# Hybrid attention, retention and convolution block with squared-ReLU feed-forward network

A Trainium2 kernel in Tile, and a series of changes to it. Each change is traced through the code, then its result is given.

The kernel sends a normalised input through convolution, differential attention and retention branches, merges the gated branches, and applies an output projection and a squared-ReLU feed-forward network. The float32 operands of most products are split into two float32r parts, and TensorE sums three products of the parts into a PSUM bank. Most of the later matrix products use a scheme of seven block products named in `ORDER`, run as a software pipeline under `tc.manual_schedule()`: loop step s evacuates step s - 1, multiplies step s, prepares step s + 2, runs the `work` list, loads step s + 3 and then runs the `fetch` list. Temporary tiles come from rings of fixed size in `RING`; the hidden blocks of `up_use` go to DRAM by stores on the GpSimd queue and return as operands through `turn_over` or `last_u`. In that loop each engine takes its own queue in code order, and the framework's semaphores order accesses to a tile across engines.

## The inputs

The reference program's inputs, by name, type and shape:

~~~text
x: float32 [1, 1024, 1024]
meta_tokens: float32 [16, 1024]
norm1_w: float32 [1, 1024]
w_in: float32 [1, 1024, 12288]
conv_w: float32 [1, 3, 1024]
diff_lambda: float32 [1, 4, 64]
diff_subln_w: float32 [1, 128]
w_branch: float32 [1, 3, 1024, 1024]
w_out: float32 [1, 1024, 1024]
norm2_w: float32 [1, 1024]
w_up: float32 [1, 1024, 4096]
w_down: float32 [1, 4096, 1024]
final_norm_w: float32 [1024]
~~~

## The kernel

This version passes the check below. Parts that the changes do not touch are left out, as marked.

~~~python
import math
from contextlib import ExitStack, nullcontext
import numpy as np
import concourse.bacc as bacc
import concourse.bass as bass
import concourse.tile as tile
from concourse import mybir
from concourse._compat import with_exitstack
from concourse.bass_utils import run_bass_kernel_spmd
F32 = mybir.dt.float32
F32R = mybir.dt.float32r
I32 = mybir.dt.int32
AF = mybir.ActivationFunctionType
ALU = mybir.AluOpType
P = 128
D = 1024
SEQ = 1024
META = 16
T = SEQ + META
KT = D // P
FF = 4 * D
EPS = 1e-6
NEG = -1e30
LAM_INIT = 0.8 - 0.6 * math.exp(-0.3 * 0)
RH = 4
DH = 8
G_RQ, G_RK, G_RV, G_RG = 0, 4, 8, 16
G_DQ, G_DK, G_DV = 24, 32, 40
G_CB, G_CC, G_CX, G_GATE = 48, 56, 64, 72
CH_ALL = ((0, 348), (348, 346), (694, 346))
CH_TOK = ((META, 512), (META + 512, 512))
CH_CONV = ((META - 2, 342), (META + 340, 342), (META + 682, 342))
V_N1, V_N2, V_FN, V_CONV, V_SUB = 0, 8, 16, 24, 48
R_GK, R_KD, R_KM, R_S, R_S2 = 0, 4, 8, 12, 16
C_Z, C_ID, C_MASK, C_RT = 0, T, T + P, T + 2 * P
C_W = T + 2 * P + 20
SLOTS = {"H": 16, "A": 6, "Q": 4, "B": 4, "S": 2, "C": 8, "t2": 7, "R": 1}
PSB = {"mm": 3, "s": 2, "t": 2, "o": 1}
TCK = dict(schedule_with_timeline_sim=True)
TURNS = ("mm", "s", "t", "mm", "s", "t", "mm")
LOE = (0, 1)
SQP = (2,)
SQL = 0
VL = 2
HP = 0
LAG = 1
POOLF = ((1, 2, 3, 5, 6, 7), (1, 3, 5, 7), (1, 5))
TAIL = ((0, 512), (512, 256), (768, 256))
ATT_WAITS = (0, 0, 1, 1, 1, 2, 2, 2, 1, 1, 2, 2)
RET_WAITS = (2, 1, 2, 1, 2, 1, 2, 1, 2)
def split_cols(n):
    k = max(1, -(-n // 512))
    out, c = [], 0
    for i in range(k):
        w = -(-(n - c) // (k - i))
        w += w % 2
        w = min(w, n - c)
        out.append((c, w))
        c += w
    return out
@with_exitstack
def trunk_kernel(ctx: ExitStack, tc, x, w_in, w_branch, w_out, w_up, w_down, w_down2, w_down3, vecs, lam_in, consts, y):
    nc = tc.nc
    PSUM = bass.MemoryType.PSUM
    mixers, gates = ExitStack(), ExitStack()
    cp = ctx.enter_context(tc.tile_pool(name="cp", bufs=1, side="left"))
    sm = mixers.enter_context(tc.tile_pool(name="sm", bufs=6, side="left"))
    ap = mixers.enter_context(tc.tile_pool(name="ap", bufs=1, side="left"))
    sp = mixers.enter_context(tc.tile_pool(name="sp", bufs=1, side="left"))
    xp = gates.enter_context(tc.tile_pool(name="xp", bufs=1, side="right"))
    wp = gates.enter_context(tc.tile_pool(name="wp", bufs=3, side="right"))
    ps = gates.enter_context(tc.tile_pool(name="ps", bufs=1, space=PSUM))
    dp = ctx.enter_context(tc.tile_pool(name="dp", bufs=1, space=bass.MemoryType.DRAM))
    uid = [0]
    def slot(tag, shape, dt=F32):
        uid[0] += 1
        return (xp if tag in ("H", "R", "t2") else sp).tile(shape, dt, tag=tag, bufs=SLOTS[tag], name=f"{tag}{uid[0]}")
    def bank(tag):
        uid[0] += 1
        return ps.tile([P, 512], F32, tag=tag, bufs=PSB[tag], name=f"p{tag}{uid[0]}")
    def small(shape, tag, dt=F32, bufs=4):
        uid[0] += 1
        return sm.tile(shape, dt, tag=tag, bufs=bufs, name=f"{tag}{uid[0]}")
    def dram(shape):
        uid[0] += 1
        return dp.tile(shape, F32, tag=f"d{uid[0]}", name=f"d{uid[0]}")
    v = nc.vector
    a = nc.scalar
    def f32(ap):
        return ap.bitcast(F32)
    cst = ap.tile([P, C_W], F32, name="cst")
    vec = cp.tile([P, 49], F32, name="vec")
    onesr = cp.tile([P, P], F32R, name="onesr")
    epst = cp.tile([P, 1], F32, name="epst")
    wsub = cp.tile([P, 1], F32, name="wsub")
    nlam = cp.tile([P, 1], F32, name="nlam")
    ma = [ap.tile([96, 256], F32R, name=f"ma{i}") for i in range(1)]
    vm = [ap.tile([96, P], F32R, name=f"vm{i}") for i in range(2)]
    ident = cst[:, C_ID:C_ID + P]
    mask = cst[:, C_MASK:C_MASK + P]
    zb = cst[:, C_Z:C_Z + T]
    def rt(col, h, n=P):
        return cst[0:n, C_RT + col + h:C_RT + col + h + 1]
    with tc.high_priority():
        a.preload_act_table_set("natural_log_exp_and_others")
    v.memset(epst, EPS)
    ones = f32(onesr)
    v.memset(ones, 1.0)
    for t in ma + vm:
        v.memset(f32(t), 0.0)
    def split(src, hi, lo, eng=None):
        a.copy(out=hi, in_=src)
        (eng or v).tensor_tensor(out=lo, in0=src, in1=f32(hi), op=ALU.subtract)
    HW = D // 2
    def weights(src, tag=None, lo_eng=nc.gpsimd):
        out = []
        with tc.high_priority():
            for z in range(2):
                uid[0] += 1
                raw = wp.tile([P, HW], F32, tag="raw", name=f"raw{uid[0]}")
                nc.sync.dma_start(out=raw, in_=src[:, z * HW:(z + 1) * HW])
                if tag is None:
                    hi = wp.tile([P, HW], F32R, tag="whi", name=f"whi{uid[0]}")
                    lo = wp.tile([P, HW], F32R, tag="wlo", name=f"wlo{uid[0]}")
                else:
                    both = slot(tag, [P, 2, HW], F32R)
                    hi, lo = both[:, 0], both[:, 1]
                split(raw, hi, lo, lo_eng)
                out.append((hi, lo))
        return out
    def kstep(pt, wt, xs, i, c0, w, start, stop):
        hi, lo = wt[i // 4]
        s = slice((i % 4) * P, (i % 4 + 1) * P)
        xh, xl = xs[i]
        nc.tensor.matmul(pt, lhsT=hi[:, s], rhs=xh[:, c0:c0 + w], start=start, stop=False)
        nc.tensor.matmul(pt, lhsT=hi[:, s], rhs=xl[:, c0:c0 + w], start=False, stop=False)
        nc.tensor.matmul(pt, lhsT=lo[:, s], rhs=xh[:, c0:c0 + w], start=False, stop=stop)
    turns = ["mm"]
    spin = [0]
    def next_bank():
        spin[0] += 1
        return bank(turns[spin[0] % len(turns)])
    def gemm(wt, xs, c0, w):
        pt = next_bank()[:, 0:w]
        n = len(xs)
        for i in range(n):
            kstep(pt, wt, xs, i, c0, w, i == 0, i == n - 1)
        return pt
    def gemm2(wt, xs):
        pts = [next_bank() for _ in range(2)]
        n = len(xs)
        for i in range(n):
            for j in range(2):
                kstep(pts[j], wt, xs, i, j * 512, 512, i == 0, i == n - 1)
        return pts
    def rstd_from(ssq, n, r, u):
        a.activation(out=r, in_=ssq, func=AF.Ln, scale=1.0 / n, bias=epst)
        a.activation(out=r, in_=r, func=AF.Exp, scale=-0.5)
        v.scalar_tensor_tensor(out=u, in0=ssq, scalar=n * EPS, in1=r, op0=ALU.add, op1=ALU.mult)
        v.scalar_tensor_tensor(out=u, in0=u, scalar=-0.5 / n, in1=r, op0=ALU.mult, op1=ALU.mult)
        v.scalar_tensor_tensor(out=r, in0=u, scalar=1.5, in1=r, op0=ALU.add, op1=ALU.mult)
        return r
    def split_scaled(src, scale, hi, lo):
        a.activation(out=hi, in_=src, func=AF.Copy, scale=scale)
        v.scalar_tensor_tensor(out=lo, in0=src, scalar=scale, in1=f32(hi), op0=ALU.mult, op1=ALU.subtract)
    xr = [slot("C", [P, T]) for _ in range(KT)]
    def load_x(ks):
        with tc.high_priority():
            for k in ks:
                nc.sync.dma_start(out=xr[k], in_=x[:, k, :])
    H = [(slot("H", [P, T], F32R), slot("H", [P, T], F32R)) for _ in range(KT)]
    R = slot("R", [P, T])
    def first_groups(g0, g1):
        load_x(range(0, 1))
        with tc.high_priority():
            nc.sync.dma_start(out=vec, in_=vecs)
        wts = [weights(w_in[g0], lo_eng=nc.vector if LOE[0] else nc.gpsimd)]
        load_x(range(1, 3))
# ... lines 179 to 181 left out
        def step(j, i):
            for (c0, w), pt in zip(CH_ALL, pts[j]):
                kstep(pt[:, 0:w], wts[j], H, i, c0, w, i == 0, i == KT - 1)
        def squares(k):
            a.activation(out=xr[k], in_=xr[k], func=AF.Square)
            if 0 < k < KT - 1:
                (nc.gpsimd if k in SQP else v).tensor_tensor(out=xr[0], in0=xr[0], in1=xr[k], op=ALU.add)
# ... lines 189 to 207 left out
    def scaled(out, pt, c0, w):
        v.tensor_tensor(out=out, in0=pt, in1=R[:, c0:c0 + w], op=ALU.mult)
    def lambdas():
        lamt = slot("t2", [P, 320])
        nc.sync.dma_start(out=lamt[:, 0:256], in_=lam_in)
        lp = lamt[:, 256:320]
        ls = small([P, 4], "ls", bufs=1)
        for i in range(2):
            v.tensor_tensor(out=lp, in0=lamt[:, i * 128:i * 128 + 64], in1=lamt[:, i * 128 + 64:i * 128 + 128], op=ALU.mult)
            v.tensor_reduce(out=ls[:, i:i + 1], in_=lp, axis=mybir.AxisListType.X, op=ALU.add)
        a.activation(out=ls[:, 2:4], in_=ls[:, 0:2], func=AF.Exp)
        v.tensor_tensor(out=nlam, in0=ls[:, 3:4], in1=ls[:, 2:3], op=ALU.subtract)
        v.tensor_scalar(out=nlam, in0=nlam, scalar1=-LAM_INIT, scalar2=None, op0=ALU.add)
        v.tensor_scalar(out=wsub, in0=vec[:, V_SUB:V_SUB + 1], scalar1=1.0 - LAM_INIT, scalar2=None, op0=ALU.mult)
    dT, cT, rT = (dram([P, KT, SEQ]) for _ in range(3))
    def meta_stack(dst, src, first, scale=None):
        n = src.shape[-1]
        hi_rows = (0, 64) if first else (0, 32)
# ... lines 226 to 236 left out
    def transpose_pairs(src, ncol, each):
        for half in range(2):
            tp = bank("t")
            for i in range(4):
                c0 = META + (half * 4 + i) * P
                nc.tensor.transpose(tp[:, i * P:(i + 1) * P], src[:, c0:c0 + P], ident)
            each(half, tp)
# ... lines 244 to 292 left out
    def diff_attn(h, ops):
# ... lines 294 to 297 left out
        def logits(b, m, st):
# ... lines 299 to 323 left out
            return pt
        def combine(p0, p1, st):
            rs = small([P, 2], "rs")
            v.reciprocal(out=rs, in_=st)
            v.tensor_scalar(out=p1, in0=p1, scalar1=rs[:, 1:2], scalar2=nlam, op0=ALU.mult, op1=ALU.mult)
            v.scalar_tensor_tensor(out=p0, in0=p0, scalar=rs[:, 0:1], in1=p1, op0=ALU.mult, op1=ALU.add)
# ... lines 330 to 360 left out
        def subnorm(g):
            oc = o32[:, g * 256:(g + 1) * 256]
            wk = slot("t2", [P, 2, 256])
            sq = slot("t2", [P, 2, 256], F32R)
            a.activation(out=wk[:, 0], in_=oc, func=AF.Square)
            split(wk[:, 0], sq[:, 0], sq[:, 1])
            ssq = bank("t")[:, 0:256]
            nc.tensor.matmul(ssq, lhsT=onesr, rhs=sq[:, 0], start=True, stop=False)
            nc.tensor.matmul(ssq, lhsT=onesr, rhs=sq[:, 1], start=False, stop=True)
            r = rstd_from(ssq, P, wk[:, 0], wk[:, 1])
            v.scalar_tensor_tensor(out=oc, in0=oc, scalar=wsub, in1=r, op0=ALU.mult, op1=ALU.mult)
# ... lines 372 to 443 left out
            def put_v(i, tp):
                split(tp.rearrange("p (c v) -> p c v", v=P), vt[i][0][:, :, z * P:(z + 1) * P], vt[i][1][:, :, z * P:(z + 1) * P])
# ... lines 446 to 474 left out
    def mm3(out, l, r, start, stop):
        nc.tensor.matmul(out, lhsT=l[0], rhs=r[0], start=start, stop=False)
        nc.tensor.matmul(out, lhsT=l[0], rhs=r[1], start=False, stop=False)
        nc.tensor.matmul(out, lhsT=l[1], rhs=r[0], start=False, stop=stop)
# ... lines 479 to 484 left out
        def put_k(i, tp):
            c = slice(i * 512, i * 512 + 512)
            a.activation(out=kth[:, c], in_=tp, func=AF.Copy, scale=rt(R_KD, h))
            v.scalar_tensor_tensor(out=ktl[:, c], in0=tp, scalar=rt(R_KD, h), in1=f32(kth[:, c]),
                                   op0=ALU.mult, op1=ALU.subtract)
# ... lines 490 to 516 left out
        def turn(c, ysb):
            tp = bank("t")
            for z in range(2):
                for j in range(2):
                    nc.tensor.transpose(tp[:, (2 * z + j) * P:(2 * z + j + 1) * P], ysb[:, j, z * P:(z + 1) * P], ident)
            for z in range(2):
                a.copy(out=yt[z][:, c * P:(c + 2) * P], in_=tp[:, z * 256:z * 256 + 256])
# ... lines 524 to 570 left out
    def chain(*gens):
        for g in gens:
            yield from g
    def weave(core, fill):
        for n in core:
            for _ in range(n):
                next(fill, None)
        for _ in fill:
            pass
# ... lines 580 to 588 left out
    for h in range(RH):
        for t in late:
            t()
        late.clear()
        ops = box.pop(0)
        yt = []
        fill = []
        if prev is not None:
            fill.append(ret_gate(h - 1, prev))
        if h + 1 < RH:
# ... lines 599 to 605 left out
    pa = ctx.enter_context(tc.tile_pool(name="pa", side="left", **reuse))
    mp = ctx.enter_context(tc.tile_pool(name="mp", side="left", **reuse))
    RING = {"raw": 10, "w": 5, "t": 6, "g": 3, "k": 2, "X": 16}
    def half(i):
        return slice(i * 512, (i + 1) * 512)
    def temp(tag, shape, dt=F32):
        uid[0] += 1
        return (mp if tag in ("raw", "w") else mq).tile(shape, dt, tag=tag, bufs=RING[tag], name=f"{tag}{uid[0]}")
    def opnd(first, shape):
        uid[0] += 1
        pool, n = (pa, 8) if first else (pb, 6)
        return pool.tile(shape, F32R, tag="op", bufs=n, name=f"op{uid[0]}")
    ORDER = ("B11", "B21", "T1", "B22", "T2", "T3", "T4")
    PLAIN = {"B11": (0, 0), "B21": (1, 0), "B22": (1, 1)}
    BR = ((2, cT), (1, dT), (0, rT))
    GD = {br: dram([P, KT, SEQ]) for br, _ in BR}
    READY = ORDER[:5]
    TD = {br: {n: dram([P, 2, 4, 512] if n in READY else [P, 4, 512]) for n in ORDER} for br, _ in BR}
    def ready(br, k, n, src):
        w = temp("w", [P, 2, 512], F32R)
        split(src, w[:, 0], w[:, 1])
        nc.gpsimd.dma_start(out=TD[br][n][:, :, k], in_=f32(w))
    def branch_sums(br, k):
        src = dict(BR)[br]
        b = {}
        for z in range(2):
            for j in range(2):
                b[z, j] = temp("raw", [P, 512])
                nc.sync.dma_start(out=b[z, j], in_=src[:, 4 * z + k, half(j)])
        for n, zj in PLAIN.items():
            ready(br, k, n, b[zj])
        t1 = temp("raw", [P, 512])
        v.tensor_tensor(out=t1, in0=b[0, 1], in1=b[0, 0], op=ALU.subtract)
        t3, t2, t4 = b[1, 1], b[0, 0], b[1, 0]
        v.tensor_tensor(out=t3, in0=t3, in1=b[0, 1], op=ALU.subtract)
        v.tensor_tensor(out=t2, in0=t2, in1=t3, op=ALU.add)
        v.tensor_tensor(out=t4, in0=t4, in1=t2, op=ALU.subtract)
        for n, t in (("T3", t3), ("T4", t4)):
            nc.gpsimd.dma_start(out=TD[br][n][:, k], in_=t)
        ready(br, k, "T1", t1)
        ready(br, k, "T2", t2)
    turns[:] = TURNS
    last_sig = None
    SET = {}
    sums_todo = [(br, k) for br, _ in BR for k in range(4)]
    for n, (br, f) in enumerate((br, f) for br, _ in BR for f in range(KT)):
        wt = weights(w_in[G_GATE + br * KT + f], lo_eng=v)
        for c0, w in CH_TOK:
            pt = gemm(wt, H, c0, w)
            gt = slot("t2", [P, 512])
            scaled(gt, pt, c0, w)
            last_sig = a.activation(out=gt, in_=gt, func=AF.Sigmoid)
            nc.gpsimd.dma_start(out=GD[br][:, f, c0 - META:c0 - META + w], in_=gt)
        if n % 2 == 1:
            branch_sums(*sums_todo.pop(0))
        if 10 <= n < 18 and n % 2 == 0:
            name = ORDER[(n - 10) // 2]
            SET[name] = [opnd(True, [P, 4, 512]) for _ in range(2)]
            for z in range(2):
                nc.sync.dma_start(out=f32(SET[name][z]), in_=TD[2][name][:, z])
    gates.close()
    pb = ctx.enter_context(tc.tile_pool(name="pb", side="right", **reuse))
    mq = ctx.enter_context(tc.tile_pool(name="mq", side="right", **reuse))
    p8 = ctx.enter_context(tc.tile_pool(name="p8", space=PSUM, **reuse))
    def acc_bank():
        uid[0] += 1
        return p8.tile([P, 512], F32, tag="b", bufs=8, name=f"pb{uid[0]}")
    LP, LL = 2, 3
    steps = []
    work = {}
    fetch = {}
    soon = {}
    def at(table, s, fn):
        table.setdefault(s, []).append(fn)
    class Quad:
        def __init__(self, srcs, nk, B, use, pre=False):
            self.srcs, self.nk, self.B, self.use, self.pre = srcs, nk, B, use, pre
            self.A = [[None, None] for _ in range(7)]
            self.raw = {}
            self.kept = {}
        def fill(self, i):
            for p in range(2):
                t = temp("raw", [P, 512])[:, 0:self.nk * P]
                nc.sync.dma_start(out=t, in_=self.srcs[p][i])
                self.raw[p, i] = t
        def load(self, i):
            if i < 2:
                self.fill(i)
            if i == 2:
                for z in ((0, 1, 2, 3) if self.pre else (2, 3)):
                    self.fill(z)
        def op(self, i, p, src):
            w = temp("w", [P, 2, 512], F32R)[:, :, 0:self.nk * P]
            split(src, w[:, 0], w[:, 1])
            self.A[i][p] = (w[:, 0], w[:, 1])
        def prep(self, i, half):
            r = self.raw
            comb = lambda d, x0, x1, o: v.tensor_tensor(out=d, in0=x0, in1=x1, op=o)
            for p in range(2) if half == 0 else ():
                if i == 2:
                    s1 = r[p, 4] = temp("raw", [P, 512])[:, 0:self.nk * P]
                    comb(s1, r[p, 2], r[p, 3], ALU.add)
                elif i == 3:
                    comb(r[p, 4], r[p, 4], r[p, 0], ALU.subtract)
                    comb(r[p, 1], r[p, 1], r[p, 4], ALU.subtract)
                elif i == 5:
                    comb(r[p, 0], r[p, 0], r[p, 2], ALU.subtract)
            self.op(i, half, r[half, (0, 1, 4, 1, 4, 0, 3)[i]])
        def pe(self, i, p):
            if i == 0:
                self.kept["ch", p] = acc_bank()
            if i == 1 or i == 2:
                self.kept["pt", p] = acc_bank()
            pt = self.kept["pt" if i in (1, 2, 3) else "ch", p]
            more = i >= 3
            w, b, nk = self.A[i][p], self.B[ORDER[i]], self.nk
            for k in range(nk):
                s = slice(k * P, (k + 1) * P)
                first = k == 0 and not more
                nc.tensor.matmul(pt, lhsT=w[0][:, s], rhs=b[0][:, k], start=first, stop=False, skip_group_check=True)
                nc.tensor.matmul(pt, lhsT=w[0][:, s], rhs=b[1][:, k], start=False, stop=False, skip_group_check=True)
                nc.tensor.matmul(pt, lhsT=w[1][:, s], rhs=b[0][:, k], start=False, stop=k == nk - 1, skip_group_check=True)
        def keep(self, pt):
            t = temp("t", [P, 512])
            a.copy(out=t, in_=pt)
            return t
        def copy(self, i, p):
            K = self.kept
            if i == 2:
                K["p5", p] = self.keep(K["pt", p])
            elif i == 4:
                K["u2", p] = self.keep(K["ch", p])
            elif i == 5:
                self.add(K["ch", p], K["p5", p])
        def add(self, pt, sb):
            v.tensor_tensor(out=sb, in0=pt, in1=sb, op=ALU.add)
        def evac(self, i, p):
            K = self.kept
            if i == 0:
                K["p1", p] = self.keep(K["ch", p])
            elif i == 1:
                self.add(K["pt", p], K["p1", p])
                self.use(p, 0, 0, K["p1", p])
            elif i == 4:
                self.add(K["pt", p], K["u2", p])
                self.use(p, 0, 1, K["u2", p])
            elif i == 5:
                self.use(p, 1, 1, K["p5", p])
            elif i == 6:
                self.use(p, 1, 0, K["ch", p])
    def open_op(B, name, nk, left):
        if nk == 4:
            B[name] = (opnd(left, [P, 4, 512]), opnd(left, [P, 4, 512]))
        else:
            both = opnd(left, [P, 2, 2, 512])
            B[name] = (both[:, 0], both[:, 1])
    G = nc.gpsimd
    def turn_over(L, B, nk, source, in_parts, left_names):
        def load(name, z):
            if z == 0:
                open_op(B, name, nk, name in left_names)
            G.dma_start(out=f32(B[name][z]), in_=source(name)[:, z])
        whole = []
        for i, name in enumerate(ORDER):
            if name in in_parts:
                for z in range(2):
                    at(fetch, L + i + 1 + z, lambda name=name, z=z: load(name, z))
            else:
                at(fetch, L + i + 1, lambda name=name: whole_load(name))
                whole += [(name, k) for k in range(nk)]
        def whole_load(name):
            open_op(B, name, nk, name in left_names)
            G.dma_start(out=f32(B[name][1]), in_=source(name))
        def split_op(name, k):
            oh, ol = B[name]
            split(f32(ol[:, k]), oh[:, k], ol[:, k])
        n0 = 7 - len(whole) // nk
        for n, (name, k) in enumerate(whole):
            at(work, L + n0 + 3 + n // 3 * (1 if nk == 4 else 2), lambda name=name, k=k: split_op(name, k))
    def product_step(q, i):
        steps.append((lambda: q.load(i), lambda p: q.prep(i, p), lambda p: q.pe(i, p), lambda p: q.evac(i, p), lambda p: q.copy(i, p)))
    def pairs_of(w, quad):
        return [[w[2 * p + r][:, half(z)] for r in range(2) for z in range(2)] for p in (2 * quad, 2 * quad + 1)]
    M = {}
    FIRST = ORDER[:4]
    SETS = {2: SET, 1: {}, 0: {}}
    for n, (br, _) in enumerate(BR):
        for quad in range(2):
            L = len(steps)
            gt = {}
            def gate_load(r, j, br=br, quad=quad, gt=gt):
                for p in range(2):
                    gt[p, r, j] = temp("g", [P, 512])
                    nc.sync.dma_start(out=gt[p, r, j], in_=GD[br][:, 4 * quad + 2 * p + r, half(j)])
            def use(p, r, j, src, br=br, quad=quad, gt=gt):
                f = 4 * quad + 2 * p + r
                g = gt[p, r, j]
                if br == 2:
                    M[f, j] = temp("X", [P, 512])
                    v.tensor_tensor(out=M[f, j], in0=src, in1=g, op=ALU.mult)
                else:
                    v.tensor_tensor(out=g, in0=src, in1=g, op=ALU.mult)
                    v.tensor_tensor(out=M[f, j], in0=M[f, j], in1=g, op=ALU.add)
            for s, (r, j) in ((-1, (0, 0)), (2, (0, 1)), (4, (1, 1)), (5, (1, 0))):
                at(fetch, L + s, lambda r=r, j=j, fn=gate_load: fn(r, j))
            q = Quad(pairs_of(w_branch[br * KT:(br + 1) * KT], quad), 4, SETS[br], use)
            for i in range(7):
                product_step(q, i)
        if n < 2:
            nxt = BR[n + 1][0]
            turn_over(L, SETS[nxt], 4, lambda name, nxt=nxt: TD[nxt][name], READY, FIRST)
    def last_load(name):
        open_op(SET, name, 4, False)
        if name in READY:
            for z in range(2):
                G.dma_start(out=f32(SET[name][z]), in_=TD[2][name][:, z])
        else:
            G.dma_start(out=f32(SET[name][1]), in_=TD[2][name])
    def last_split(name):
        oh, ol = SET[name]
        for k in range(4):
            split(f32(ol[:, k]), oh[:, k], ol[:, k])
    for i, name in enumerate(ORDER[4:]):
        at(fetch, i, lambda name=name: last_load(name))
        if name not in READY:
            at(work, 2 + i, lambda name=name: last_split(name))
    MO = {}
    KO = (0, 1, 2, 3, 4, 6, 5, 7)
    def merged(f, js):
        if f not in MO:
            MO[f] = opnd(True, [P, 2, SEQ])
        for j in js:
            split(M[f, j], MO[f][:, 0, half(j)], MO[f][:, 1, half(j)])
    for s, todo in ((3, ((0, (0, 1)), (1, (0, 1)))), (4, ((2, (0, 1)), (3, (0, 1)))), (5, ((4, (0,)), (6, (0,)))),
                    (8, ((4, (1,)), (6, (1,)))), (9, ((5, (1,)), (7, (1,))))):
        for f, js in todo:
            at(work, L + s, lambda f=f, js=js: merged(f, js))
    at(soon, L + 7, lambda: [merged(f, (0,)) for f in (5, 7)])
    S0 = len(steps)
    X2 = {}
    xd = dram([P, KT, SEQ])
    xin, sq, acc, R2 = {}, {}, {}, {}
    class Out:
        def __init__(self, j, f):
            self.j, self.f = j, f
            self.w = []
        def load(self):
            self.raw = [temp("raw", [P, 512]) for _ in range(2)]
            for z in range(2):
                nc.sync.dma_start(out=self.raw[z], in_=w_out[self.f][:, half(z)])
        def load_x(self):
            self.x = temp("g", [P, 512])
            nc.sync.dma_start(out=self.x, in_=x[:, self.f, META + self.j * 512:META + self.j * 512 + 512])
        def prep(self, z):
            w = temp("w", [P, 2, 512], F32R)
            split(self.raw[z], w[:, 0], w[:, 1])
            self.w.append(w)
        def pe(self, p):
            if p == 0:
                self.pt = acc_bank()
            for n in range(4 * p, 4 * p + 4):
                k = KO[n]
                wt, s = self.w[k // 4], slice(k % 4 * P, k % 4 * P + P)
                mh, ml = MO[k][:, 0, half(self.j)], MO[k][:, 1, half(self.j)]
                nc.tensor.matmul(self.pt, lhsT=wt[:, 0, s], rhs=mh, start=n == 0, stop=False)
                nc.tensor.matmul(self.pt, lhsT=wt[:, 0, s], rhs=ml, start=False, stop=False)
                nc.tensor.matmul(self.pt, lhsT=wt[:, 1, s], rhs=mh, start=False, stop=n == 7)
        def evac(self, p):
            if p == 0:
                return
            f, j = self.f, self.j
            xc = X2[f, j] = temp("X", [P, 512])
            v.tensor_tensor(out=xc, in0=self.pt, in1=self.x, op=ALU.add)
            if f == 0:
                acc[j] = temp("k", [P, 512])
                a.activation(out=acc[j], in_=xc, func=AF.Square)
            else:
                sq[j] = temp("t", [P, 512])
                a.activation(out=sq[j], in_=xc, func=AF.Square)
                if f < KT - 1:
                    v.tensor_tensor(out=acc[j], in0=acc[j], in1=sq[j], op=ALU.add)
        def store(self):
            G.dma_start(out=xd[:, self.f, half(self.j)], in_=X2[self.f, self.j])
    for j in range(2):
        for f in range(KT):
            o = Out(j, f)
            s = len(steps)
            at(fetch, s - 2, o.load_x)
            at(fetch, s + 1, o.store)
            steps.append((o.load, o.prep, o.pe, o.evac, lambda p: None))
    def token_scale(j):
        ssq = acc_bank()
        nc.tensor.matmul(ssq, lhsT=ones, rhs=acc[j], start=True, stop=False)
        nc.tensor.matmul(ssq, lhsT=ones, rhs=sq[j], start=False, stop=True)
        R2[j] = rstd_from(ssq, D, temp("k", [P, 512]), temp("t", [P, 512]))
    US = {}
    U_LEFT = ORDER[3:]
    def blk(z, j, k):
        return X2[4 * z + k, j]
    def normalise(z, j, k):
        xc = blk(z, j, k)
        f = 4 * z + k
        v.scalar_tensor_tensor(out=xc, in0=xc, scalar=vec[:, V_N2 + f:V_N2 + f + 1], in1=R2[j], op0=ALU.mult, op1=ALU.mult)
    def up_ops(name, src, ks):
        if name not in US:
            open_op(US, name, 4, name in U_LEFT)
        for k in ks:
            split(blk(*src, k), US[name][0][:, k], US[name][1][:, k])
    def up_plain(name, ks):
        for k in ks:
            normalise(*PLAIN[name], k)
        up_ops(name, PLAIN[name], ks)
    def differ(dst, x0, x1, ks=range(4)):
        for k in ks:
            v.tensor_tensor(out=blk(*dst, k), in0=blk(*x0, k), in1=blk(*x1, k), op=ALU.subtract)
    def up_t1(ks):
        for k in ks:
            normalise(0, 1, k)
        differ((0, 1), (0, 1), (0, 0), ks)
        up_ops("T1", (0, 1), ks)
    E0 = len(steps)
    mid = {S0 + 9: lambda: token_scale(0), E0: lambda: token_scale(1)}
    for n, name in enumerate(ORDER[:2]):
        for z in range(2):
            at(work, S0 + 10 + 2 * n + z, lambda name=name, z=z: up_plain(name, (2 * z, 2 * z + 1)))
    def up_norm(name):
        for k in range(4):
            normalise(*PLAIN[name], k)
    for n, fn in ((1, lambda: up_t1((0, 1))), (2, lambda: up_t1((2, 3))), (3, lambda: up_norm("B22")),
                  (4, lambda: up_ops("B22", (1, 1), range(4))), (5, lambda: differ((1, 1), (1, 1), (0, 1))),
                  (6, lambda: up_ops("T2", (1, 1), range(4))), (6, lambda: differ((0, 0), (1, 1), (0, 0))),
                  (7, lambda: up_ops("T3", (0, 0), range(4))), (7, lambda: differ((1, 0), (1, 0), (1, 1))),
                  (8, lambda: up_ops("T4", (1, 0), range(4)))):
        at(work, E0 + n, fn)
    BLOCKS = ((0, 4), (4, 4), (8, 4), (12, 2))
    U_READY = ("B11", "B21")
    UD = [{name: dram([P, 2, n, 512] if name in U_READY else [P, n, 512]) for name in ORDER} for _, n in BLOCKS]
    UL = [dram([P, SEQ]) for _ in range(4)]
    FIRST_U = ["g", "g", "g", "k"]
    now = [0]
    def up_use(pair):
        U = {}
        def put(dst, src):
            at(fetch, now[0] + 1, lambda: G.dma_start(out=dst, in_=src))
        def store(name, *src):
            for b, (p0, n) in enumerate(BLOCKS):
                if p0 <= pair < p0 + n:
                    if len(src) == 1:
                        put(UD[b][name][:, pair - p0], src[0])
                    else:
                        for z in range(2):
                            put(UD[b][name][:, z, pair - p0], src[z])
        def use(p, r, j, src):
            if pair in (4, 5) and (r, j) == (0, 0):
                u = src
            else:
                u = temp(FIRST_U[pair] if pair < 4 and (r, j) == (0, 0) else "X", [P, 512])
            U[r, j] = u
            a.activation(out=u, in_=src, func=AF.Relu)
            a.activation(out=u, in_=u, func=AF.Square)
            if pair >= 14:
                put(UL[2 * (pair - 14) + r][:, half(j)], u)
                return
            if (r, j) == (1, 1):
                store("B22", u)
            if (r, j) == (1, 0):
                at(work, now[0] + 3 + 3 * p, sums)
        def sums():
            t3, t2, t4 = (temp("X", [P, 512]) for _ in range(3))
            v.tensor_tensor(out=t3, in0=U[1, 1], in1=U[0, 1], op=ALU.subtract)
            v.tensor_tensor(out=t2, in0=t3, in1=U[0, 0], op=ALU.add)
            v.tensor_tensor(out=U[0, 1], in0=U[0, 1], in1=U[0, 0], op=ALU.subtract)
            v.tensor_tensor(out=t4, in0=U[1, 0], in1=t2, op=ALU.subtract)
            for name, t in (("T1", U[0, 1]), ("T3", t3), ("T2", t2), ("T4", t4)):
                store(name, t)
            for name in U_READY:
                u, h = U[PLAIN[name]], temp("X", [P, 512])
                split(u, h.bitcast(F32R), u.bitcast(F32R))
                store(name, h, u)
        return use
    ups = []
    for q in range(8):
        uses = [up_use(p) for p in (2 * q, 2 * q + 1)]
        ups.append(Quad(pairs_of(w_up, q), 4, US, lambda p, r, j, src, uses=uses: uses[p](p, r, j, src), pre=q < 3))
    for q, i in [(q, i) for q in range(3) for i in range(2)] + [(q, i) for q in range(3) for i in range(2, 7)] + \
            [(q, i) for q in range(3, 8) for i in range(7)]:
        product_step(ups[q], i)
    DS = [{} for _ in BLOCKS]
    D0 = len(steps)
    XR = {}
    def load_res(p, r, j):
        XR[2 * p + r, j] = temp("X", [P, 512])
        nc.sync.dma_start(out=XR[2 * p + r, j], in_=xd[:, 2 * p + r, half(j)])
    for quad in range(2):
        for s, (r, j) in ((-2, (0, 0)), (-1, (1, 1)), (0, (0, 1)), (2, (1, 0))):
            for p in range(2):
                at(fetch, D0 + 7 * quad + s, lambda p=2 * quad + p, r=r, j=j: load_res(p, r, j))
    def down_use(p, r, j, src):
        xc = XR[2 * p + r, j]
        v.tensor_tensor(out=xc, in0=src, in1=xc, op=ALU.add)
    for b, (p0, nk) in enumerate(BLOCKS):
        turn_over(len(steps) - 7, DS[b], nk, lambda name, b=b: UD[b][name], U_READY, U_LEFT)
        for quad in range(2):
            srcs = []
            for fp in (2 * quad, 2 * quad + 1):
                w = w_down[4 * b + fp] if nk == 4 else w_down2[fp]
                srcs.append([w[:, (2 * r + z) * nk * P:(2 * r + z + 1) * nk * P] for r in range(2) for z in range(2)])
            q = Quad(srcs, nk, DS[b], lambda p, r, j, src, quad=quad: down_use(2 * quad + p, r, j, src))
            for i in range(7):
                product_step(q, i)
    us, wts = [], []
    def last_u(j):
        both = opnd(True, [P, 2, SEQ])
        G.dma_start(out=f32(both[:, 1]), in_=UL[j])
        us.append((both[:, 0], both[:, 1]))
    def last_u_split(j):
        for i in range(2):
            split(f32(us[j][1][:, half(i)]), us[j][0][:, half(i)], us[j][1][:, half(i)])
    def last_w(fp):
        w = opnd(False, [P, 2, 2, HW])
        pair = []
        for z in range(2):
            raw = temp("raw", [P, HW])
            nc.sync.dma_start(out=raw, in_=w_down3[fp][:, z * HW:(z + 1) * HW])
            split(raw, w[:, z, 0], w[:, z, 1])
            pair.append((w[:, z, 0], w[:, z, 1]))
        wts.append(pair)
    N = len(steps)
    for j in range(4):
        at(fetch, N - 12 + j, lambda j=j: last_u(j))
        at(work, N - 9 + 2 * j, lambda j=j: last_u_split(j))
        at(work, (N - 8 + 2 * j) if j < 3 else N, lambda j=j: last_w(j))
    with tc.issue_after(getattr(last_sig, "ins", last_sig)):
        a.preload_act_table_set("natural_log_exp_and_others")
    with tc.manual_schedule():
        for s in range(-LL, N + 2):
            now[0] = s
            if 0 < s <= N:
                steps[s - 1][4](1)
                steps[s - 1][3](0)
                steps[s - 1][3](1)
            for fn in soon.get(s, ()):
                fn()
            if 0 <= s < N:
                steps[s][2](0)
                if s in mid:
                    mid[s]()
                steps[s][2](1)
            if 0 <= s + LP < N:
                steps[s + LP][1](0)
            if 0 <= s < N:
                steps[s][4](0)
            if 0 <= s + LP < N:
                steps[s + LP][1](1)
            for fn in work.get(s, ()):
                fn()
            if 0 <= s + LL < N:
                steps[s + LL][0]()
            for fn in fetch.get(s, ()):
                fn()
    def last_down(c0, w):
        acc = None
        j, c = c0 // 512, slice(c0 % 512, c0 % 512 + w)
        for f in range(KT):
            pt = acc_bank()[:, 0:w]
            for i in range(4):
                kstep(pt, [wts[f // 2][f % 2]], us, i, c0, w, i == 0, i == 3)
            xc = XR[f, j][:, c]
            v.tensor_tensor(out=xc, in0=pt, in1=xc, op=ALU.add)
            sq = temp("t", [P, w])
            a.activation(out=sq, in_=xc, func=AF.Square)
            if f == 0:
# ... lines 1078 to 1082 left out
        ssq = acc_bank()[:, 0:w]
        nc.tensor.matmul(ssq, lhsT=ones, rhs=acc, start=True, stop=False)
        nc.tensor.matmul(ssq, lhsT=ones, rhs=sq, start=False, stop=True)
        r = rstd_from(ssq, D, temp("t", [P, w]), temp("t", [P, w]))
        n = 2
        for k2 in range(KT // n):
            ot = f32(opnd(False, [P, n, w]))
            for k in range(n):
                eng = nc.gpsimd if (n * k2 + k) % 8 in POOLF[TAIL.index((c0, w))] else v
                eng.tensor_tensor(out=ot[:, k], in0=XR[n * k2 + k, j][:, c], in1=r, op=ALU.mult)
            nc.sync.dma_start(out=y[:, n * k2:n * k2 + n, c0:c0 + w], in_=ot)
            yield
    pieces = [last_down(c0, w) for c0, w in TAIL]
    for _ in range(KT):
        next(pieces[0])
    for done, cur in zip(pieces, pieces[1:]):
        for f in range(KT):
            next(cur)
            if f >= LAG:
                next(done, None)
        for _ in done:
            pass
    for _ in pieces[-1]:
# ... lines 1106 to 1124 left out
def tile_cols(w):
    k, n = w.shape
    return np.ascontiguousarray(w.reshape(k // P, P, n // P, P).transpose(2, 1, 0, 3)).reshape(n // P, P, k)
def kernel(x, meta_tokens, norm1_w, w_in, conv_w, diff_lambda, diff_subln_w, w_branch, w_out,
# ... lines 1129 to 1154 left out
    aps = [nc.dram_tensor(k, t.shape, F32, kind="ExternalInput").ap() for k, t in arrays.items()]
    out = nc.dram_tensor("y", (P, KT, SEQ), F32, kind="ExternalOutput").ap()
# ... lines 1157 to 1162 left out
~~~

## The check

Each version is built for the chip and then run in the instruction-level simulator with its race detector on. The run must end, and the outputs must be finite and agree with the reference within bounds. A version can fail by a data race (a PSUM bank conflict among them), a semaphore race, a deadlock, NaN or inf, wrong values, a read of memory that it has not written, or a refusal by the build. The simulator fills memory that was never written with NaN and refuses most reads of bytes that still belong to an earlier tile. Tile gives a tile its slot at its first write; tiles of one tag take their slots in the order in which the code first writes them, while other ready work may be reordered; a deadlock over slots is found when the kernel is built.

## Change 1, to the kernel above

~~~diff
--- before.py
+++ after.py
@@ -997,7 +997,7 @@
         XR[2 * p + r, j] = temp("X", [P, 512])
         nc.sync.dma_start(out=XR[2 * p + r, j], in_=xd[:, 2 * p + r, half(j)])
     for quad in range(2):
-        for s, (r, j) in ((-2, (0, 0)), (-1, (1, 1)), (0, (0, 1)), (2, (1, 0))):
+        for s, (r, j) in ((0, (0, 0)), (2, (0, 1)), (3, (1, 1)), (4, (1, 0))):
             for p in range(2):
                 at(fetch, D0 + 7 * quad + s, lambda p=2 * quad + p, r=r, j=j: load_res(p, r, j))
     def down_use(p, r, j, src):
~~~

The change moves the `load_res` fetches of the residual blocks into `XR` to later steps and loads `(0, 1)` ahead of `(1, 1)`. Two things are to be checked: whether every `XR` tile is loaded before `down_use` reads it, and whether each takes an `"X"` slot whose earlier tile has its last read, including stores queued by `put`, ahead of that load in the schedule.

The branches take 42 steps, `Out` 16 and `ups` 56, so `D0` is 114. For `quad` 0 the fetches fall in steps 114, 116, 117 and 118. `evac` of products 1, 4, 5 and 6 calls `down_use` for `(0, 0)`, `(0, 1)`, `(1, 1)` and `(1, 0)` in steps 116, 119, 120 and 121, and `quad` 1 is seven steps later on both sides. Each load stands two or three steps ahead of its read, and `xd` is fully stored by step 58.

After the work list of step 113, pair 13 holds eight `"X"` tiles: three of `U`, `t3`, `t2`, `t4` and two `h`, since `U[1, 1]` is last read for `t3`. Pairs 14 and 15 hold four. The fetches of step 113 store two of these, and step 114 adds two for `(1, 0)`, which makes 12; the first two `XR` tiles make 14. The stores of steps 114 and 115 release 12. No other `"X"` tile follows, so the remaining 14 loads end at exactly 16 slots.

Verdict: it passes the check.

Result: the version passed the check.

## Change 2, on top of change 1

~~~diff
--- before.py
+++ after.py
@@ -112,13 +112,14 @@
         a.copy(out=hi, in_=src)
         (eng or v).tensor_tensor(out=lo, in0=src, in1=f32(hi), op=ALU.subtract)
     HW = D // 2
+    last_load = [None]
     def weights(src, tag=None, lo_eng=nc.gpsimd):
         out = []
         with tc.high_priority():
             for z in range(2):
                 uid[0] += 1
                 raw = wp.tile([P, HW], F32, tag="raw", name=f"raw{uid[0]}")
-                nc.sync.dma_start(out=raw, in_=src[:, z * HW:(z + 1) * HW])
+                last_load[0] = nc.sync.dma_start(out=raw, in_=src[:, z * HW:(z + 1) * HW])
                 if tag is None:
                     hi = wp.tile([P, HW], F32R, tag="whi", name=f"whi{uid[0]}")
                     lo = wp.tile([P, HW], F32R, tag="wlo", name=f"wlo{uid[0]}")
@@ -939,22 +940,30 @@
         at(work, E0 + n, fn)
     BLOCKS = ((0, 4), (4, 4), (8, 4), (12, 2))
     U_READY = ("B11", "B21")
-    UD = [{name: dram([P, 2, n, 512] if name in U_READY else [P, n, 512]) for name in ORDER} for _, n in BLOCKS]
-    UL = [dram([P, SEQ]) for _ in range(4)]
+    U_PARTS = [U_READY if n == 4 else ORDER for _, n in BLOCKS]
+    UD = [{name: dram([P, 2, n, 512] if name in U_PARTS[b] else [P, n, 512]) for name in ORDER} for b, (_, n) in enumerate(BLOCKS)]
+    UL = [dram([P, 2, SEQ]) for _ in range(4)]
     FIRST_U = ["g", "g", "g", "k"]
     now = [0]
+    spare = [0]
+    def pick_h():
+        spare[0] += 1
+        return "gggkk"[spare[0] % 5]
     def up_use(pair):
         U = {}
         def put(dst, src):
             at(fetch, now[0] + 1, lambda: G.dma_start(out=dst, in_=src))
-        def store(name, *src):
-            for b, (p0, n) in enumerate(BLOCKS):
-                if p0 <= pair < p0 + n:
-                    if len(src) == 1:
-                        put(UD[b][name][:, pair - p0], src[0])
-                    else:
-                        for z in range(2):
-                            put(UD[b][name][:, z, pair - p0], src[z])
+        b = min(pair // 4, 3)
+        def in_parts(u, dst):
+            h = temp(pick_h() if pair >= 12 else "X", [P, 512])
+            split(u, h.bitcast(F32R), u.bitcast(F32R))
+            put(dst(0), h)
+            put(dst(1), u)
+        def store(name, u):
+            if name in U_PARTS[b]:
+                in_parts(u, lambda z: UD[b][name][:, z, pair - 4 * b])
+            else:
+                put(UD[b][name][:, pair - 4 * b], u)
         def use(p, r, j, src):
             if pair in (4, 5) and (r, j) == (0, 0):
                 u = src
@@ -964,31 +973,32 @@
             a.activation(out=u, in_=src, func=AF.Relu)
             a.activation(out=u, in_=u, func=AF.Square)
             if pair >= 14:
-                put(UL[2 * (pair - 14) + r][:, half(j)], u)
+                at(work, now[0] + 1, lambda: in_parts(u, lambda z: UL[2 * (pair - 14) + r][:, z, half(j)]))
                 return
-            if (r, j) == (1, 1):
+            if (r, j) == (1, 1) and "B22" not in U_PARTS[b]:
                 store("B22", u)
             if (r, j) == (1, 0):
-                at(work, now[0] + 3 + 3 * p, sums)
+                at(work, now[0] + 3 + (2 if pair in (10, 11) else 3) * p, sums)
         def sums():
             t3, t2, t4 = (temp("X", [P, 512]) for _ in range(3))
             v.tensor_tensor(out=t3, in0=U[1, 1], in1=U[0, 1], op=ALU.subtract)
             v.tensor_tensor(out=t2, in0=t3, in1=U[0, 0], op=ALU.add)
             v.tensor_tensor(out=U[0, 1], in0=U[0, 1], in1=U[0, 0], op=ALU.subtract)
             v.tensor_tensor(out=t4, in0=U[1, 0], in1=t2, op=ALU.subtract)
-            for name, t in (("T1", U[0, 1]), ("T3", t3), ("T2", t2), ("T4", t4)):
+            done = (("T1", U[0, 1]), ("T3", t3), ("T2", t2), ("T4", t4), ("B11", U[0, 0]), ("B21", U[1, 0]))
+            if "B22" in U_PARTS[b]:
+                rest = done[4:] + (("B22", U[1, 1]),)
+                at(work, now[0] + 1, lambda: [store(name, t) for name, t in rest])
+                done = done[:4]
+            for name, t in done:
                 store(name, t)
-            for name in U_READY:
-                u, h = U[PLAIN[name]], temp("X", [P, 512])
-                split(u, h.bitcast(F32R), u.bitcast(F32R))
-                store(name, h, u)
         return use
     ups = []
     for q in range(8):
         uses = [up_use(p) for p in (2 * q, 2 * q + 1)]
         ups.append(Quad(pairs_of(w_up, q), 4, US, lambda p, r, j, src, uses=uses: uses[p](p, r, j, src), pre=q < 3))
     for q, i in [(q, i) for q in range(3) for i in range(2)] + [(q, i) for q in range(3) for i in range(2, 7)] + \
-            [(q, i) for q in range(3, 8) for i in range(7)]:
+            [(q, i) for q in (6, 3, 4, 5, 7) for i in range(7)]:
         product_step(ups[q], i)
     DS = [{} for _ in BLOCKS]
     D0 = len(steps)
@@ -1004,7 +1014,7 @@
         xc = XR[2 * p + r, j]
         v.tensor_tensor(out=xc, in0=src, in1=xc, op=ALU.add)
     for b, (p0, nk) in enumerate(BLOCKS):
-        turn_over(len(steps) - 7, DS[b], nk, lambda name, b=b: UD[b][name], U_READY, U_LEFT)
+        turn_over(len(steps) - 7, DS[b], nk, lambda name, b=b: UD[b][name], U_PARTS[b], U_LEFT)
         for quad in range(2):
             srcs = []
             for fp in (2 * quad, 2 * quad + 1):
@@ -1016,11 +1026,8 @@
     us, wts = [], []
     def last_u(j):
         both = opnd(True, [P, 2, SEQ])
-        G.dma_start(out=f32(both[:, 1]), in_=UL[j])
+        G.dma_start(out=f32(both), in_=UL[j])
         us.append((both[:, 0], both[:, 1]))
-    def last_u_split(j):
-        for i in range(2):
-            split(f32(us[j][1][:, half(i)]), us[j][0][:, half(i)], us[j][1][:, half(i)])
     def last_w(fp):
         w = opnd(False, [P, 2, 2, HW])
         pair = []
@@ -1033,7 +1040,6 @@
     N = len(steps)
     for j in range(4):
         at(fetch, N - 12 + j, lambda j=j: last_u(j))
-        at(work, N - 9 + 2 * j, lambda j=j: last_u_split(j))
         at(work, (N - 8 + 2 * j) if j < 3 else N, lambda j=j: last_w(j))
     with tc.issue_after(getattr(last_sig, "ins", last_sig)):
         a.preload_act_table_set("natural_log_exp_and_others")
~~~

The change stores the last `up_use` blocks in `UD[3]` and `UL` as split parts, with `h` from `pick_h`, and runs quad 6 of `ups` before quad 3. Two things are to be checked: whether each `h` finds a `"g"` or `"k"` slot whose earlier `put` is already issued, and whether both parts in `UD[3]` and `UL` are written before `turn_over` and `last_u` read them.

Quad 6 now takes steps 79 to 85, so `sums` of pairs 12 and 13 runs in steps 89 and 92, with the three `rest` stores in steps 90 and 93. The `U` tiles of pairs 0 to 3 on `"g"` and `"k"` were stored by step 81. `pick_h` gives g, g, k, k in step 89 and g, g, g in step 90; then k, k, g, g and g, k, k. In steps 90 and 93 a copy does wait for a slot, but on the GpSimd queue the stores that free it stand behind nothing but stores of blocks already written: operand loads for the down blocks start only in step 108. Quad 7 then asks for g, g in step 110, g, k in 113, k, g in 114 and g, g in 115, never above three `"g"` and two `"k"`.

`rest` is bound before `done` is cut, so all seven names get `dst(0)` and `dst(1)`, stored in steps 90 to 94; `turn_over` of block 3 reads from step 150. `UL` is stored in steps 111 to 116, and `last_u` reads from `N - 12`, step 158. Both buffers are complete when read.

Verdict: it passes the check.

Result: the version passed the check.

## Change 3, on top of change 2

~~~diff
--- before.py
+++ after.py
@@ -657,13 +657,14 @@
             scaled(gt, pt, c0, w)
             last_sig = a.activation(out=gt, in_=gt, func=AF.Sigmoid)
             nc.gpsimd.dma_start(out=GD[br][:, f, c0 - META:c0 - META + w], in_=gt)
-        if n % 2 == 1:
-            branch_sums(*sums_todo.pop(0))
-        if 10 <= n < 18 and n % 2 == 0:
-            name = ORDER[(n - 10) // 2]
-            SET[name] = [opnd(True, [P, 4, 512]) for _ in range(2)]
-            for z in range(2):
-                nc.sync.dma_start(out=f32(SET[name][z]), in_=TD[2][name][:, z])
+        with tc.issue_after(getattr(last_load[0], "ins", last_load[0])):
+            if n % 2 == 1:
+                branch_sums(*sums_todo.pop(0))
+            if 10 <= n < 18 and n % 2 == 0:
+                name = ORDER[(n - 10) // 2]
+                SET[name] = [opnd(True, [P, 4, 512]) for _ in range(2)]
+                for z in range(2):
+                    nc.sync.dma_start(out=f32(SET[name][z]), in_=TD[2][name][:, z])
     gates.close()
     pb = ctx.enter_context(tc.tile_pool(name="pb", side="right", **reuse))
     mq = ctx.enter_context(tc.tile_pool(name="mq", side="right", **reuse))
@@ -780,9 +781,10 @@
         def split_op(name, k):
             oh, ol = B[name]
             split(f32(ol[:, k]), oh[:, k], ol[:, k])
-        n0 = 7 - len(whole) // nk
-        for n, (name, k) in enumerate(whole):
-            at(work, L + n0 + 3 + n // 3 * (1 if nk == 4 else 2), lambda name=name, k=k: split_op(name, k))
+        n0 = 8 - len(whole) // nk
+        turns = [8, 8, 10, 10, 10, 10, 11, 11] if len(whole) == 8 else [n0 + 2 + n // 3 for n in range(len(whole))]
+        for n, (name, k) in zip(turns, whole):
+            at(work, L + n, lambda name=name, k=k: split_op(name, k))
     def product_step(q, i):
         steps.append((lambda: q.load(i), lambda p: q.prep(i, p), lambda p: q.pe(i, p), lambda p: q.evac(i, p), lambda p: q.copy(i, p)))
     def pairs_of(w, quad):
@@ -998,7 +1000,7 @@
         uses = [up_use(p) for p in (2 * q, 2 * q + 1)]
         ups.append(Quad(pairs_of(w_up, q), 4, US, lambda p, r, j, src, uses=uses: uses[p](p, r, j, src), pre=q < 3))
     for q, i in [(q, i) for q in range(3) for i in range(2)] + [(q, i) for q in range(3) for i in range(2, 7)] + \
-            [(q, i) for q in (6, 3, 4, 5, 7) for i in range(7)]:
+            [(q, i) for q in range(3, 8) for i in range(7)]:
         product_step(ups[q], i)
     DS = [{} for _ in BLOCKS]
     D0 = len(steps)
@@ -1007,7 +1009,7 @@
         XR[2 * p + r, j] = temp("X", [P, 512])
         nc.sync.dma_start(out=XR[2 * p + r, j], in_=xd[:, 2 * p + r, half(j)])
     for quad in range(2):
-        for s, (r, j) in ((0, (0, 0)), (2, (0, 1)), (3, (1, 1)), (4, (1, 0))):
+        for s, (r, j) in ((-2, (0, 0)), (-1, (1, 1)), (0, (0, 1)), (2, (1, 0))):
             for p in range(2):
                 at(fetch, D0 + 7 * quad + s, lambda p=2 * quad + p, r=r, j=j: load_res(p, r, j))
     def down_use(p, r, j, src):
~~~

The change queues gate-phase loads behind `last_load`, retimes `split_op`, restores the ascending order of `ups` and moves the `load_res` fetches. Two things are to be checked: whether the loads under `tc.issue_after` hold back nothing that `last_load[0]` itself waits for, and whether the `h` tiles of `sums` and of pairs 14 and 15 fit the `"g"` and `"k"` slots until their `put` stores are issued.

`last_load[0]` is the second raw load of the same iteration's `weights`. It waits for `wp` slots that splits and products of earlier iterations free. The block's loads on `nc.sync` follow it in the code, so the edge points forward and closes no circle.

Quad 6 takes steps 100 to 106, so `sums` of pair 13 runs in step 113. Nine `pick_h` calls precede it. Calls 10 to 13 give g, g, g, k; pairs 14 and 15 then get k and g for `U[0, 1]`: a fourth `"g"` tile on three slots. The three holders are stored in step 114, on GpSimd behind `whole_load` of `"T4"`. That load first writes an `"op"` tile of `pa`, which must follow the `oh` of `"T2"`, first written by `split_op` in the work list of step 114. Its `a.copy` queues on ScalarE behind the waiting copy of `h`. Copy waits for store, store for load, load for copy.

The early `load_res` is a second fault: with seven tiles of pair 13 and four `XR`, `U[1, 0]` of pair 15 becomes the seventeenth `"X"` tile. That is step 114; step 113 comes first.

Verdict: it deadlocks.

Result: the version deadlocked.

~~~text
DeadlockException: Deadlock detected!
Tile g3393_19597 (needed by I-19598, InstTensorCopy from kernel.py::112) is waiting for a slot of tag 'g' of pool 'mq' (bufs=3); all of that tag's slots are held by g3388_19582, g3389_19585, g3390_19588.
If the tiles on a line above must be live at the same time, raise bufs= for their tag or give some of them another tag.
  line 1165, in kernel: with tile.TileContext(nc, **TCK) as tc:
~~~

## Change 4, on top of change 2

~~~diff
--- before.py
+++ after.py
@@ -945,17 +945,13 @@
     UL = [dram([P, 2, SEQ]) for _ in range(4)]
     FIRST_U = ["g", "g", "g", "k"]
     now = [0]
-    spare = [0]
-    def pick_h():
-        spare[0] += 1
-        return "gggkk"[spare[0] % 5]
     def up_use(pair):
         U = {}
         def put(dst, src):
             at(fetch, now[0] + 1, lambda: G.dma_start(out=dst, in_=src))
         b = min(pair // 4, 3)
         def in_parts(u, dst):
-            h = temp(pick_h() if pair >= 12 else "X", [P, 512])
+            h = temp("X", [P, 512])
             split(u, h.bitcast(F32R), u.bitcast(F32R))
             put(dst(0), h)
             put(dst(1), u)
@@ -978,27 +974,24 @@
             if (r, j) == (1, 1) and "B22" not in U_PARTS[b]:
                 store("B22", u)
             if (r, j) == (1, 0):
-                at(work, now[0] + 3 + (2 if pair in (10, 11) else 3) * p, sums)
+                at(work, now[0] + 3 + (2 if pair >= 12 else 3) * p, sums)
         def sums():
             t3, t2, t4 = (temp("X", [P, 512]) for _ in range(3))
             v.tensor_tensor(out=t3, in0=U[1, 1], in1=U[0, 1], op=ALU.subtract)
             v.tensor_tensor(out=t2, in0=t3, in1=U[0, 0], op=ALU.add)
             v.tensor_tensor(out=U[0, 1], in0=U[0, 1], in1=U[0, 0], op=ALU.subtract)
             v.tensor_tensor(out=t4, in0=U[1, 0], in1=t2, op=ALU.subtract)
-            done = (("T1", U[0, 1]), ("T3", t3), ("T2", t2), ("T4", t4), ("B11", U[0, 0]), ("B21", U[1, 0]))
+            for name, t in (("T1", U[0, 1]), ("T3", t3), ("T2", t2), ("T4", t4), ("B11", U[0, 0]), ("B21", U[1, 0])):
+                store(name, t)
             if "B22" in U_PARTS[b]:
-                rest = done[4:] + (("B22", U[1, 1]),)
-                at(work, now[0] + 1, lambda: [store(name, t) for name, t in rest])
-                done = done[:4]
-            for name, t in done:
-                store(name, t)
+                store("B22", U[1, 1])
         return use
     ups = []
     for q in range(8):
         uses = [up_use(p) for p in (2 * q, 2 * q + 1)]
         ups.append(Quad(pairs_of(w_up, q), 4, US, lambda p, r, j, src, uses=uses: uses[p](p, r, j, src), pre=q < 3))
     for q, i in [(q, i) for q in range(3) for i in range(2)] + [(q, i) for q in range(3) for i in range(2, 7)] + \
-            [(q, i) for q in (6, 3, 4, 5, 7) for i in range(7)]:
+            [(q, i) for q in range(3, 8) for i in range(7)]:
         product_step(ups[q], i)
     DS = [{} for _ in BLOCKS]
     D0 = len(steps)
~~~

The change takes every `h` from `"X"`, makes all stores of `sums` in one step, retimes `sums` and restores the ascending order of `ups`. Two things are to be checked: whether the live `U`, `t3`, `t2`, `t4` and `h` tiles fit the 16 `"X"` slots until their `put` stores are issued, and whether `UD[3]` is fully written before `turn_over` loads it.

Quad 6 takes steps 100 to 106, quad 7 steps 107 to 113. `sums` of pair 13 runs in step 112: four `U`, then `t3`, `t2`, `t4` and seven `h`, 14 tiles stored in the fetches of step 113. `U[0, 1]` of pairs 14 and 15 fills the 16 `"X"` slots. On ScalarE step 113 opens with `a.activation(out=u, in_=src, func=AF.Relu)` for `U[1, 1]` of pair 14, which waits for a store.

On GpSimd those stores stand behind `whole_load` of `"T3"`, listed first in that step (`L` is 107). It first writes an `"op"` tile of `pa`, and the `oh` of `"B22"` precedes it in the code: `split_op` number 4, in the work list of step 113. That `a.copy` sits on ScalarE behind the Relu, and the Trainium skill's PSUM page calls that queue strict FIFO. Relu waits for store, store for load, load for copy, copy for Relu.

`UD[3]` itself is ordered: stores in steps 111 and 113, loads from step 150. The slots alone stop the build.

Verdict: it deadlocks.

Result: the version deadlocked.

~~~text
DeadlockException: Deadlock detected!
Tile X3389_19557 (needed by I-19558, InstActivation from kernel.py::969) is waiting for a slot of tag 'X' of pool 'mq' (bufs=16); all of that tag's slots are held by X3282_18975, X3303_19110, X3309_19152, X3322_19209, X3371_19477, X3372_19481, X3375_19521, X3376_19522, X3377_19523, X3378_19528, X3379_19531, X3380_19534, X3381_19537, X3382_19540, X3383_19543, X3384_19546.
If the tiles on a line above must be live at the same time, raise bufs= for their tag or give some of them another tag.
  line 1156, in kernel: with tile.TileContext(nc, **TCK) as tc:
~~~

## Change 5, on top of change 2

~~~diff
--- before.py
+++ after.py
@@ -657,13 +657,14 @@
             scaled(gt, pt, c0, w)
             last_sig = a.activation(out=gt, in_=gt, func=AF.Sigmoid)
             nc.gpsimd.dma_start(out=GD[br][:, f, c0 - META:c0 - META + w], in_=gt)
-        if n % 2 == 1:
-            branch_sums(*sums_todo.pop(0))
-        if 10 <= n < 18 and n % 2 == 0:
-            name = ORDER[(n - 10) // 2]
-            SET[name] = [opnd(True, [P, 4, 512]) for _ in range(2)]
-            for z in range(2):
-                nc.sync.dma_start(out=f32(SET[name][z]), in_=TD[2][name][:, z])
+        with tc.issue_after(getattr(last_load[0], "ins", last_load[0])):
+            if n % 2 == 1:
+                branch_sums(*sums_todo.pop(0))
+            if 10 <= n < 18 and n % 2 == 0:
+                name = ORDER[(n - 10) // 2]
+                SET[name] = [opnd(True, [P, 4, 512]) for _ in range(2)]
+                for z in range(2):
+                    nc.sync.dma_start(out=f32(SET[name][z]), in_=TD[2][name][:, z])
     gates.close()
     pb = ctx.enter_context(tc.tile_pool(name="pb", side="right", **reuse))
     mq = ctx.enter_context(tc.tile_pool(name="mq", side="right", **reuse))
@@ -780,9 +781,10 @@
         def split_op(name, k):
             oh, ol = B[name]
             split(f32(ol[:, k]), oh[:, k], ol[:, k])
-        n0 = 7 - len(whole) // nk
-        for n, (name, k) in enumerate(whole):
-            at(work, L + n0 + 3 + n // 3 * (1 if nk == 4 else 2), lambda name=name, k=k: split_op(name, k))
+        n0 = 8 - len(whole) // nk
+        turns = [8, 8, 10, 10, 10, 10, 11, 11] if len(whole) == 8 else [n0 + 2 + n // 3 for n in range(len(whole))]
+        for n, (name, k) in zip(turns, whole):
+            at(work, L + n, lambda name=name, k=k: split_op(name, k))
     def product_step(q, i):
         steps.append((lambda: q.load(i), lambda p: q.prep(i, p), lambda p: q.pe(i, p), lambda p: q.evac(i, p), lambda p: q.copy(i, p)))
     def pairs_of(w, quad):
@@ -987,8 +989,7 @@
             v.tensor_tensor(out=t4, in0=U[1, 0], in1=t2, op=ALU.subtract)
             done = (("T1", U[0, 1]), ("T3", t3), ("T2", t2), ("T4", t4), ("B11", U[0, 0]), ("B21", U[1, 0]))
             if "B22" in U_PARTS[b]:
-                rest = done[4:] + (("B22", U[1, 1]),)
-                at(work, now[0] + 1, lambda: [store(name, t) for name, t in rest])
+                at(work, now[0] + 1, lambda: [store(name, t) for name, t in done[4:] + (("B22", U[1, 1]),)])
                 done = done[:4]
             for name, t in done:
                 store(name, t)
~~~

The change queues gate-phase loads behind `last_load`, retimes `split_op`, and builds the list of deferred stores inside the lambda of `sums`. Two things are to be checked: whether `split_op` fills each operand after its load and before `pe` reads it, and whether the deferred lambda stores every block of `UD[3]` that `done` does not store at once.

For a branch, `"T3"` and `"T4"` are loaded in steps L + 6 and L + 7, split at offsets 8, 8, 10, 10 and 10, 10, 11, 11, and read by `pe` at 12 and 13. For a down block with 20 pieces the offset is 5 + n // 3: the five operands are loaded at 3 to 7, first split at 5, 6, 7, 9 and 10, finished by 6, 7, 8, 10 and 11, and read from 9 to 13. Block 3 has no whole operand. Every split lies between its load and its product.

In `sums`, `done` starts with six entries. The lambda is only queued; the next line, `done = done[:4]`, rebinds the name that the lambda looks up. One step later `done[4:]` is empty, so only `("B22", U[1, 1])` is stored. The loop at once stored `"T1"`, `"T3"`, `"T2"` and `"T4"`. Pairs 12 and 13 are the only writers of `UD[3]`, so its `"B11"` and `"B21"` are never written. In step 150 `load` reads the whole first part of `"B11"`, and the simulator's fill is NaN.

Verdict: it produces NaN or inf.

Result: the version produced NaN or inf.

~~~text
NonfiniteError: d2452_14196 has 131072 nan elements, 100%
~~~

## Change 6, on top of change 2

~~~diff
--- before.py
+++ after.py
@@ -657,13 +657,14 @@
             scaled(gt, pt, c0, w)
             last_sig = a.activation(out=gt, in_=gt, func=AF.Sigmoid)
             nc.gpsimd.dma_start(out=GD[br][:, f, c0 - META:c0 - META + w], in_=gt)
-        if n % 2 == 1:
-            branch_sums(*sums_todo.pop(0))
-        if 10 <= n < 18 and n % 2 == 0:
-            name = ORDER[(n - 10) // 2]
-            SET[name] = [opnd(True, [P, 4, 512]) for _ in range(2)]
-            for z in range(2):
-                nc.sync.dma_start(out=f32(SET[name][z]), in_=TD[2][name][:, z])
+        with tc.issue_after(getattr(last_load[0], "ins", last_load[0])):
+            if n % 2 == 1:
+                branch_sums(*sums_todo.pop(0))
+            if 10 <= n < 18 and n % 2 == 0:
+                name = ORDER[(n - 10) // 2]
+                SET[name] = [opnd(True, [P, 4, 512]) for _ in range(2)]
+                for z in range(2):
+                    nc.sync.dma_start(out=f32(SET[name][z]), in_=TD[2][name][:, z])
     gates.close()
     pb = ctx.enter_context(tc.tile_pool(name="pb", side="right", **reuse))
     mq = ctx.enter_context(tc.tile_pool(name="mq", side="right", **reuse))
@@ -780,9 +781,9 @@
         def split_op(name, k):
             oh, ol = B[name]
             split(f32(ol[:, k]), oh[:, k], ol[:, k])
-        n0 = 7 - len(whole) // nk
-        for n, (name, k) in enumerate(whole):
-            at(work, L + n0 + 3 + n // 3 * (1 if nk == 4 else 2), lambda name=name, k=k: split_op(name, k))
+        turns = [5] + [6] * 3 + [7] * 2 + [8] * 2 + [9] * 2 + [10] * 4 + [11] * 6
+        for n, (name, k) in zip(turns[len(turns) - len(whole):], whole):
+            at(work, L + n, lambda name=name, k=k: split_op(name, k))
     def product_step(q, i):
         steps.append((lambda: q.load(i), lambda p: q.prep(i, p), lambda p: q.pe(i, p), lambda p: q.evac(i, p), lambda p: q.copy(i, p)))
     def pairs_of(w, quad):
@@ -940,22 +941,18 @@
         at(work, E0 + n, fn)
     BLOCKS = ((0, 4), (4, 4), (8, 4), (12, 2))
     U_READY = ("B11", "B21")
-    U_PARTS = [U_READY if n == 4 else ORDER for _, n in BLOCKS]
+    U_PARTS = [U_READY for _, n in BLOCKS]
     UD = [{name: dram([P, 2, n, 512] if name in U_PARTS[b] else [P, n, 512]) for name in ORDER} for b, (_, n) in enumerate(BLOCKS)]
     UL = [dram([P, 2, SEQ]) for _ in range(4)]
     FIRST_U = ["g", "g", "g", "k"]
     now = [0]
-    spare = [0]
-    def pick_h():
-        spare[0] += 1
-        return "gggkk"[spare[0] % 5]
     def up_use(pair):
         U = {}
         def put(dst, src):
             at(fetch, now[0] + 1, lambda: G.dma_start(out=dst, in_=src))
         b = min(pair // 4, 3)
         def in_parts(u, dst):
-            h = temp(pick_h() if pair >= 12 else "X", [P, 512])
+            h = temp("X", [P, 512])
             split(u, h.bitcast(F32R), u.bitcast(F32R))
             put(dst(0), h)
             put(dst(1), u)
@@ -978,27 +975,24 @@
             if (r, j) == (1, 1) and "B22" not in U_PARTS[b]:
                 store("B22", u)
             if (r, j) == (1, 0):
-                at(work, now[0] + 3 + (2 if pair in (10, 11) else 3) * p, sums)
+                at(work, now[0] + 3 + (2 if pair >= 12 else 3) * p, sums)
         def sums():
             t3, t2, t4 = (temp("X", [P, 512]) for _ in range(3))
             v.tensor_tensor(out=t3, in0=U[1, 1], in1=U[0, 1], op=ALU.subtract)
             v.tensor_tensor(out=t2, in0=t3, in1=U[0, 0], op=ALU.add)
             v.tensor_tensor(out=U[0, 1], in0=U[0, 1], in1=U[0, 0], op=ALU.subtract)
             v.tensor_tensor(out=t4, in0=U[1, 0], in1=t2, op=ALU.subtract)
-            done = (("T1", U[0, 1]), ("T3", t3), ("T2", t2), ("T4", t4), ("B11", U[0, 0]), ("B21", U[1, 0]))
+            for name, t in (("T1", U[0, 1]), ("T3", t3), ("T2", t2), ("T4", t4), ("B11", U[0, 0]), ("B21", U[1, 0])):
+                store(name, t)
             if "B22" in U_PARTS[b]:
-                rest = done[4:] + (("B22", U[1, 1]),)
-                at(work, now[0] + 1, lambda: [store(name, t) for name, t in rest])
-                done = done[:4]
-            for name, t in done:
-                store(name, t)
+                store("B22", U[1, 1])
         return use
     ups = []
     for q in range(8):
         uses = [up_use(p) for p in (2 * q, 2 * q + 1)]
         ups.append(Quad(pairs_of(w_up, q), 4, US, lambda p, r, j, src, uses=uses: uses[p](p, r, j, src), pre=q < 3))
     for q, i in [(q, i) for q in range(3) for i in range(2)] + [(q, i) for q in range(3) for i in range(2, 7)] + \
-            [(q, i) for q in (6, 3, 4, 5, 7) for i in range(7)]:
+            [(q, i) for q in range(3, 8) for i in range(7)]:
         product_step(ups[q], i)
     DS = [{} for _ in BLOCKS]
     D0 = len(steps)
@@ -1007,7 +1001,7 @@
         XR[2 * p + r, j] = temp("X", [P, 512])
         nc.sync.dma_start(out=XR[2 * p + r, j], in_=xd[:, 2 * p + r, half(j)])
     for quad in range(2):
-        for s, (r, j) in ((0, (0, 0)), (2, (0, 1)), (3, (1, 1)), (4, (1, 0))):
+        for s, (r, j) in ((-2, (0, 0)), (-1, (1, 1)), (0, (0, 1)), (2, (1, 0))):
             for p in range(2):
                 at(fetch, D0 + 7 * quad + s, lambda p=2 * quad + p, r=r, j=j: load_res(p, r, j))
     def down_use(p, r, j, src):
@@ -1040,7 +1034,7 @@
     N = len(steps)
     for j in range(4):
         at(fetch, N - 12 + j, lambda j=j: last_u(j))
-        at(work, (N - 8 + 2 * j) if j < 3 else N, lambda j=j: last_w(j))
+        at(work, (N - 16 + j) if j < 3 else N - 1, lambda j=j: last_w(j))
     with tc.issue_after(getattr(last_sig, "ins", last_sig)):
         a.preload_act_table_set("natural_log_exp_and_others")
     with tc.manual_schedule():
~~~

The change stores pairs 12 and 13 with only `U_READY` in parts, takes every `h` from `"X"`, and retimes `split_op`, `sums`, `load_res` and `last_w`. Two things are to be checked: whether `split_op` fills every operand before `pe` reads it for each length of `whole`, and whether the live `U`, `h` and `XR` tiles fit the 16 `"X"` slots.

`turns` has 20 entries. With 20 or 8 pieces every split precedes its product. Block 3 now has ten pieces, at offsets 10 and 11, while `pe` reads `"T1"` at L + 9: a second fault, an operand part read unwritten. The simulator would meet it when the kernel runs; slot deadlocks are found before that, at build.

`"X"` reaches 16 in step 110. In step 113 `load_res` meets 16 held tiles, but waits only on the sync queue while GpSimd issues pair 13's stores and frees eight. Those slots suffice.

The ring `"raw"` has 10 slots, and `N` is 170, so `last_w(2)` runs in step 156. The quad starting there loaded two raws in step 153, two in 154 and four in 155; `prep` of product 2 in step 156 adds two `s1`. All 10 are live, and the work list follows. The load in `last_w` waits for an eleventh. The first release is `r[p, 1]`, after the `split` of product 3 in step 157. Its `a.copy` stands on ScalarE behind the copy of `last_w`, which waits for that load.

Verdict: it deadlocks.

Result: the version deadlocked.

~~~text
DeadlockException: Deadlock detected!
Tile raw3678_21474 (needed by I-21475, InstDMACopy from kernel.py::1030) is waiting for a slot of tag 'raw' of pool 'mp' (bufs=10); all of that tag's slots are held by raw3649_21337, raw3650_21339, raw3658_21389, raw3659_21391, raw3666_21437, raw3667_21439, raw3668_21441, raw3669_21443, raw3673_21463, raw3674_21465.
If the tiles on a line above must be live at the same time, raise bufs= for their tag or give some of them another tag.
  line 1157, in kernel: with tile.TileContext(nc, **TCK) as tc:
~~~
